# A change to a kernel

A Trainium2 kernel in Tile for eight cores. Each change is traced through the code before it is run; then its result is given, and at the end why.

## The reference

~~~python
import math
import jax, jax.numpy as jnp
from jax import lax
import numpy as np
D_MODEL = 1024
BATCH = 1
SEQ = 1024
DEPTH = 1
CHUNK = 64
D_MIX = D_MODEL
SB_HEADS = 8
SB_HEAD_DIM = 64
D_SB = SB_HEADS * SB_HEAD_DIM
CONV_GROUPS = 8
D_CONV = D_MIX - D_SB
CONV_WIDTH = 3
Q_BLOCK = 128
D_IN_PROJ = 3 * D_SB + 3 * D_CONV
PEER_HEADS = 8
N_KEYS = 128
N_EXPERTS = N_KEYS * N_KEYS
D_KEY = 256
D_HALF = D_KEY // 2
TOPK_HALF = 16
TOPK = 16
TOKEN_BLOCK = 128
EPS = 1e-6
kernel_name = "hymba_stickbreak_shortconv_peer_block"
def _rmsnorm(x, g):
    x32 = x.astype(jnp.float32)
    inv = lax.rsqrt(jnp.mean(x32 * x32, axis=-1, keepdims=True) + EPS)
    return (x32 * inv).astype(x.dtype) * g
def _stick_breaking(q, k, v):
    seq = q.shape[2]
    scale = 1.0 / math.sqrt(q.shape[-1])
    outs = []
    for i in range(seq // Q_BLOCK):
        q0 = i * Q_BLOCK
        kv_len = q0 + Q_BLOCK
        qb = q[:, :, q0:kv_len].astype(jnp.float32)
        kb = k[:, :, :kv_len].astype(jnp.float32)
        vb = v[:, :, :kv_len]
        z = jnp.einsum('bhqd,bhkd->bhqk', qb, kb) * scale
        t_pos = q0 + jnp.arange(Q_BLOCK)
        s_pos = jnp.arange(kv_len)
        mask = s_pos[None, :] < t_pos[:, None]
        log_beta = jax.nn.log_sigmoid(z)
        log_1m = jnp.where(mask, jax.nn.log_sigmoid(-z), 0.0)
        log_stick = lax.cumsum(log_1m, axis=3, reverse=True) - log_1m
        a = jnp.where(mask, jnp.exp(log_beta + log_stick), 0.0)
        outs.append(jnp.einsum('bhqk,bhkd->bhqd', a.astype(vb.dtype), vb))
    return jnp.concatenate(outs, axis=2)
def _short_conv(xc, b_gate, c_gate, conv_w):
    seq = xc.shape[1]
    u = c_gate * xc
    up = jnp.pad(u, ((0, 0), (CONV_WIDTH - 1, 0), (0, 0)))
    y = sum(conv_w[w] * up[:, w:w + seq] for w in range(CONV_WIDTH))
    return b_gate * y
def _peer(h, w_q, sub_keys, expert_u, expert_v):
    bsz, seq, d = h.shape
    tok = h.reshape(bsz * seq, d)
    q = (tok @ w_q).reshape(-1, PEER_HEADS, D_KEY)
    q1, q2 = q[..., :D_HALF], q[..., D_HALF:]
    s1 = jnp.einsum('thd,kd->thk', q1, sub_keys[0]).astype(jnp.float32)
    s2 = jnp.einsum('thd,kd->thk', q2, sub_keys[1]).astype(jnp.float32)
    v1, i1 = lax.top_k(s1, TOPK_HALF)
    v2, i2 = lax.top_k(s2, TOPK_HALF)
    cand_s = (v1[..., :, None] + v2[..., None, :]).reshape(-1, PEER_HEADS, TOPK_HALF * TOPK_HALF)
    cand_i = (i1[..., :, None] * N_KEYS + i2[..., None, :]).reshape(-1, PEER_HEADS, TOPK_HALF * TOPK_HALF)
    top_s, pos = lax.top_k(cand_s, TOPK)
    idx = jnp.take_along_axis(cand_i, pos, axis=-1)
    gate = jax.nn.softmax(top_s, axis=-1).astype(h.dtype)
    n_blk = tok.shape[0] // TOKEN_BLOCK
    xb = tok.reshape(n_blk, TOKEN_BLOCK, d)
    ib = idx.reshape(n_blk, TOKEN_BLOCK, PEER_HEADS, TOPK)
    gb = gate.reshape(n_blk, TOKEN_BLOCK, PEER_HEADS, TOPK)
    def block_fn(args):
        xt, it, gt = args
        u = expert_u[it]
        vv = expert_v[it]
        act = jax.nn.gelu(jnp.einsum('thkd,td->thk', u, xt), approximate=False)
        return jnp.einsum('thk,thkd->td', gt * act, vv)
    out = lax.map(block_fn, (xb, ib, gb))
    return out.reshape(bsz, seq, d)
def setup_float32(seed: int = 0) -> dict:
    key = jax.random.key(0)
    ks = jax.random.split(key, 16)
    f32 = jnp.float32
    def gain(k, n):
        return (1.0 + 0.02 * jax.random.normal(k, (DEPTH, n))).astype(f32)
    return {
        "x": jax.random.normal(ks[0], (BATCH, SEQ, D_MODEL), f32),
        "norm1_g": gain(ks[1], D_MODEL),
        "w_in": jax.random.normal(ks[2], (DEPTH, D_MODEL, D_IN_PROJ), f32) * D_MODEL ** -0.5,
        "q_norm_g": gain(ks[3], SB_HEAD_DIM),
        "k_norm_g": gain(ks[4], SB_HEAD_DIM),
        "conv_w": jax.random.normal(ks[5], (DEPTH, CONV_WIDTH, D_CONV), f32) * CONV_WIDTH ** -0.5,
        "sb_out_g": gain(ks[6], D_SB),
        "conv_out_g": gain(ks[7], D_CONV),
        "w_out": jax.random.normal(ks[8], (DEPTH, D_MIX, D_MODEL), f32) * D_MIX ** -0.5,
        "norm2_g": gain(ks[9], D_MODEL),
        "peer_w_q": jax.random.normal(ks[10], (DEPTH, D_MODEL, PEER_HEADS * D_KEY), f32) * D_MODEL ** -0.5,
        "peer_sub_keys": jax.random.normal(ks[11], (DEPTH, 2, N_KEYS, D_HALF), f32) * D_HALF ** -0.5,
        "peer_u": jax.random.normal(ks[12], (DEPTH, N_EXPERTS, D_MODEL), f32) * D_MODEL ** -0.5,
        "peer_v": jax.random.normal(ks[13], (DEPTH, N_EXPERTS, D_MODEL), f32) * 0.5,
    }
def reference_float32(x, norm1_g, w_in, q_norm_g, k_norm_g, conv_w, sb_out_g, conv_out_g,
              w_out, norm2_g, peer_w_q, peer_sub_keys, peer_u, peer_v):
    bsz, seq, _ = x.shape
    for l in range(DEPTH):
        h = _rmsnorm(x, norm1_g[l])
        proj = h @ w_in[l]
        q, k, v, xc, b_gate, c_gate = jnp.split(
            proj, [D_SB, 2 * D_SB, 3 * D_SB, 3 * D_SB + D_CONV, 3 * D_SB + 2 * D_CONV], axis=-1)
        q = _rmsnorm(q.reshape(bsz, seq, SB_HEADS, SB_HEAD_DIM), q_norm_g[l]).transpose(0, 2, 1, 3)
        k = _rmsnorm(k.reshape(bsz, seq, SB_HEADS, SB_HEAD_DIM), k_norm_g[l]).transpose(0, 2, 1, 3)
        v = v.reshape(bsz, seq, SB_HEADS, SB_HEAD_DIM).transpose(0, 2, 1, 3)
        sb = _stick_breaking(q, k, v).transpose(0, 2, 1, 3).reshape(bsz, seq, D_SB)
        cv = _short_conv(xc, b_gate, c_gate, conv_w[l])
        mixed = jnp.concatenate([_rmsnorm(sb, sb_out_g[l]), _rmsnorm(cv, conv_out_g[l])], axis=-1)
        x = x + mixed @ w_out[l]
        h2 = _rmsnorm(x, norm2_g[l])
        x = x + _peer(h2, peer_w_q[l], peer_sub_keys[l], peer_u[l], peer_v[l])
    return x
_drawn_inputs = setup_float32
def setup_float32(seed=0):
    import zlib
    import numpy as np
    out = dict(_drawn_inputs(seed))
    spreads = {}
    factors = {'q_norm_g': 11.161,
     'k_norm_g': 15.521,
     'conv_out_g': 2.81,
     'sb_out_g': 5.178,
     'norm2_g': 3.55}
    for name, (base, spread) in spreads.items():
        noise = np.random.default_rng([zlib.crc32(name.encode()), seed]).standard_normal(out[name].shape)
        drawn = base * np.exp(spread * noise) if base else spread * noise
        out[name] = __import__('jax').numpy.asarray(drawn.astype(out[name].dtype))
    for name, factor in factors.items():
        out[name] = (out[name] * factor).astype(out[name].dtype)
    return out
def setup_inputs():
    return {k: jnp.asarray(v).astype(jnp.bfloat16) for k, v in setup_float32(0).items()}
def reference(**inputs):
    out = reference_float32(**{k: v.astype(jnp.float32) for k, v in inputs.items()})
    return jax.tree.map(lambda v: v.astype(jnp.bfloat16), out)
~~~

## The kernel

This version passes the check below. Lines that stand in the diff are not repeated here, as marked.

~~~python
from concourse import mybir, bass
AF = mybir.ActivationFunctionType
OP = mybir.AluOpType
AX = mybir.AxisListType
BF = mybir.dt.bfloat16
F16 = mybir.dt.float16
F32 = mybir.dt.float32
I32 = mybir.dt.int32
GROUPS = [list(range(8))]
EPS = 1e-6
KB = 1024
# ... lines 12 to 17 stand in the diff
def kernel(tc, ins, outs):
    nc = tc.nc
    pid = nc.sync.partition_id()
# ... lines 21 to 26 stand in the diff
    with big_cm as big, nrm_cm as nrm, ps_cm as psp:
        def bt(shape, dt, off, name):
            return big.tile(shape, dt, name=name, offset=off)
        turn = {}
# ... lines 31 to 96 stand in the diff
        segs = []
        off = 0
        for a in range(8):
            nb = 16 // (a + 1)
            segs.append((a, off, nb))
            nc.gpsimd.iota(iotc[:, off:off + nb], pattern=[[1, nb]], base=a * 16, channel_multiplier=0)
            off += nb
# ... lines 104 to 265 stand in the diff
            enc = bt([128, 4, 2, 128], I32, 146 * KB, "enc")
            cand = bt([128, 4, 50], F32, 150 * KB, "cand")
            ra = bt([128, 4, 16, 16], BF, 151 * KB, "ra")
            rb = bt([128, 4, 16, 16], F32, 153 * KB, "rb")
            tmp = bt([128, 2, 128], F32, 157 * KB, "tmp")
            for m in range(2):
                qp = ps(name="qp")
                for d in range(8):
                    nc.tensor.matmul(qp[:], wq[:, d, m * 128:(m + 1) * 128], h2T[h][:, :, d, :], start=(d == 0), stop=(d == 7))
                nc.scalar.copy(qT[:, m, :], qp[:])
            vv = nrm.tile([128, 4, 2, 16], F32, name="vv")
            for t in range(4):
                spx = ps([128, 2, 128], F32, "spx")
                for j in range(2):
                    nc.tensor.matmul(spx[:, j, :], qT[:, j, t * 128:(t + 1) * 128], kT[:, j, :], start=True, stop=True)
                nc.vector.scalar_tensor_tensor(enc[:, t], spx[:].bitcast(I32), -128,
                                               iot[:].unsqueeze(1).to_broadcast([128, 2, 128]),
                                               op0=OP.bitwise_and, op1=OP.bitwise_or)
                for j in range(2):
                    ev = enc[:, t, j, :].bitcast(F32)
                    nc.vector.max(vv[:, t, j, 0:8], ev)
                    nc.vector.match_replace(tmp[:, j, :], vv[:, t, j, 0:8], ev, -3.0e38)
                    nc.vector.max(vv[:, t, j, 8:16], tmp[:, j, :])
            ii = nrm.tile([128, 4, 2, 16], I32, name="ii")
            nc.vector.tensor_scalar(ii[:], vv[:].bitcast(I32), 127, None, op0=OP.bitwise_and)
            ib = nrm.tile([128, 4, 2, 16], BF, name="ib")
            nc.vector.tensor_copy(ib[:], ii[:])
            for a, o, nb in segs:
                nc.vector.tensor_tensor(cand[:, :, o:o + nb], vv[:, :, 0, a:a + 1].to_broadcast([128, 4, nb]),
                                        vv[:, :, 1, 0:nb], op=OP.add)
            nc.vector.tensor_tensor(cand[:, :, tail_off:tail_off + 8], vv[:, :, 0, 8:16],
                                    vv[:, :, 1, 0:1].to_broadcast([128, 4, 8]), op=OP.add)
            ci = cand[:].bitcast(I32)
            nc.vector.scalar_tensor_tensor(ci, ci, -256, iotc[:].unsqueeze(1).to_broadcast([128, 4, 50]),
                                           op0=OP.bitwise_and, op1=OP.bitwise_or)
            top = nrm.tile([128, 4, 16], F32, name="top")
            for t in range(4):
                nc.vector.max(top[:, t, 0:8], cand[:, t, :])
                nc.vector.match_replace(tmp[:, 0, 0:50], top[:, t, 0:8], cand[:, t, :], -3.0e38)
                nc.vector.max(top[:, t, 8:16], tmp[:, 0, 0:50])
            pk = nrm.tile([128, 3, 4, 16], F32, name="pk")
            pos = nrm.tile([128, 4, 16], I32, name="pos")
            posb = nrm.tile([128, 4, 16], BF, name="posb")
            for j in range(2):
                if j == 0:
                    nc.vector.tensor_scalar(pos[:], top[:].bitcast(I32), 240, 4, op0=OP.bitwise_and, op1=OP.logical_shift_right)
                else:
                    nc.vector.tensor_scalar(pos[:], top[:].bitcast(I32), 15, None, op0=OP.bitwise_and)
                nc.vector.tensor_copy(posb[:], pos[:])
                for t in range(4):
                    nc.vector.tensor_tensor(ra[:, t], posb[:, t].unsqueeze(1).to_broadcast([128, 16, 16]),
                                            iotm[:, 0:16, :], op=OP.is_equal)
                    nc.vector.tensor_tensor(rb[:, t], ra[:, t], ib[:, t, j, :].unsqueeze(2).to_broadcast([128, 16, 16]), op=OP.mult)
                    nc.vector.tensor_reduce(out=pk[:, j, t, :], in_=rb[:, t].rearrange("p a k -> p k a"), axis=AX.X, op=OP.add)
            ex = nrm.tile([128, 4, 16], F32, name="ex")
            sm = nrm.tile([128, 4], F32, name="sm")
            nc.vector.tensor_tensor(ex[:], top[:], top[:, :, 0:1].to_broadcast([128, 4, 16]), op=OP.subtract)
            nc.scalar.activation(ex[:], ex[:], AF.Exp)
            nc.vector.tensor_reduce(out=sm[:], in_=ex[:], axis=AX.X, op=OP.add)
            nc.vector.reciprocal(sm[:], sm[:])
            nc.vector.tensor_tensor(pk[:, 2], ex[:], sm[:].unsqueeze(2).to_broadcast([128, 4, 16]), op=OP.mult)
            pr = bt([16, 8, 3, TO], F32, 146 * KB, "prsend")
            for j in range(3):
                pp = ps([16, 512], F32, "pp")
                for t in range(4):
                    nc.tensor.transpose(pp[:, t * 128:(t + 1) * 128], pk[:, j, t, :], idf[:])
                nc.scalar.copy(pr[:, :, j, :], pp[:].rearrange("k (s t) -> k s t", s=8))
            po = nrm.tile([128, 3, TO], F32, name="po")
            bcast(po[:], pr[:], rearrange="R k S j t -> S (R k) j t")
            pb = nrm.tile([128, 3, TO], BF, name="pb")
            nc.vector.tensor_copy(pb[:], po[:])
            return pb
        Gr = [bt([128, 8, 16, TO], BF, (128 + 16 * h) * KB, f"Gr{h}") for h in range(NH)]
        def gates(h, pb):
            Gs = bt([128, 8, 16, TO], BF, 112 * KB, "Gs")
            gv = Gs[:].rearrange("p c i t -> p t (c i)")
            for c in range(TO // 16):
                ts = slice(c * 16, c * 16 + 16)
                A = bt([128, 128, 16], BF, (160 + 8 * (c % 2)) * KB, "ohA")
                B = bt([128, 128, 16], BF, (164 + 8 * (c % 2)) * KB, "ohB")
                nc.vector.tensor_tensor(A[:], iotm[:], pb[:, 0, ts].unsqueeze(1).to_broadcast([128, 128, 16]), op=OP.is_equal)
                nc.vector.tensor_tensor(B[:], iotm[:], pb[:, 1, ts].unsqueeze(1).to_broadcast([128, 128, 16]), op=OP.is_equal)
                nc.vector.tensor_tensor(B[:], B[:], pb[:, 2, ts].unsqueeze(1).to_broadcast([128, 128, 16]), op=OP.mult)
                for t4 in range(4):
                    g = ps([128, 4, 128], F32, "g")
                    for i in range(4):
                        t = t4 * 4 + i
# ... lines 353 to 407 stand in the diff
~~~

## The check

Each version is built for the chip and then run in the instruction-level simulator with its race detector on. The run must end, and the outputs must be finite and agree with the reference within bounds. A version can fail by a data race, a semaphore race, a deadlock, NaN or inf, wrong values, a read of memory that it has not written, or a refusal by the build. The simulator fills memory that was never written with NaN and refuses most reads of bytes that still belong to an earlier tile. Tile gives a tile its slot at its first write; tiles of one tag take their slots in the order in which the code first writes them, while other ready work may be reordered; a deadlock over slots is found when the kernel is built.

## Change 1, to the kernel above

~~~diff
--- before.py
+++ after.py
@@ -12,6 +12,7 @@
 NH = 2
 TH = 512
 TO = 64
+BIG = 1.0e30
 def input_shard_spec():
     cores = ("core_a", "core_b", "hbm")
     return {"peer_u": (None, cores, None), "peer_v": (None, cores, None)}
@@ -21,6 +22,7 @@
     pida = nc.scalar.partition_id()
     x = ins["x"][0]
     out = outs[0][0]
+    E = mybir.EngineType
     big_cm = tc.sbuf_pool(name="big", bufs=1)
     nrm_cm = tc.sbuf_pool(name="nrm", bufs=1)
     ps_cm = tc.psum_pool(name="ps", bufs=8)
@@ -31,66 +33,75 @@
         def rt(shape, dt, offs, name):
             turn[name] = turn.get(name, -1) + 1
             return bt(shape, dt, offs[turn[name] % len(offs)], name)
-        def ps(shape=(128, 512), dt=F32, name="b"):
-            return psp.tile(list(shape), dt, name=name, tag="b")
+        def ps(shape=(128, 512), dt=F32, name="b", tag="b"):
+            return psp.tile(list(shape), dt, name=name, tag=tag, bufs=3 if tag == "u" else 5)
         def bcast(dst, src, **kw):
             with tc.collective(replica_groups=GROUPS, shared_outs=[dst], sems=1) as cc:
                 (r,) = cc.sems
                 inc = cc.remote_dma_broadcast_einops(dst, src, remote_sem=r, **kw)
                 cc.wait_inc(r, inc, acquire=[dst])
-        xT = bt([128, 8, 1024], BF, 112 * KB, "xT")
+        def rsqrt(dst, src, scale, tmp):
+            t, a = tmp
+            nc.vector.tensor_scalar(t, src, scale, EPS, op0=OP.mult, op1=OP.add)
+            nc.vector.tensor_scalar(a.bitcast(I32), t.bitcast(I32), 1, None, op0=OP.logical_shift_right)
+            nc.vector.tensor_scalar(dst.bitcast(I32), a.bitcast(I32), -1.0, float(0x5F375A86), op0=OP.mult, op1=OP.add)
+            for _ in range(3):
+                nc.vector.tensor_tensor(a, dst, dst, op=OP.mult)
+                nc.vector.scalar_tensor_tensor(a, a, -0.5, t, op0=OP.mult, op1=OP.mult)
+                nc.vector.scalar_tensor_tensor(dst, a, 1.5, dst, op0=OP.add, op1=OP.mult)
+        g1t = nrm.tile([8, 128], BF, name="g1t")
+        nc.scalar.dma_start(out=g1t[:], in_=ins["norm1_g"][0].rearrange("(a p) -> a p", p=128))
+        xT = [bt([128, 1024], BF, (112 + 2 * d) * KB, f"xT{d}") for d in range(8)]
+        wraw = [bt([128, 2, 6, 64], BF, int(144 + 1.5 * d) * KB, f"wraw{d}") for d in range(0, 8, 2)]
+        wi = ins["w_in"][0].rearrange("(a p) (g c) -> p a g c", p=128, g=6)
         for d in range(8):
-            nc.sync.dma_start_transpose(out=xT[:, d, :], in_=x[:, d * 128:(d + 1) * 128])
-        gt = nrm.tile([20, 128], BF, name="gt")
+            nc.sync.dma_start_transpose(out=xT[d][:], in_=x[:, d * 128:(d + 1) * 128])
+            nc.scalar.dma_start(out=wraw[d // 2][:, d % 2], in_=wi[:, d, :, bass.ds(pida * 64, 64)])
+        gt = nrm.tile([28, 128], BF, name="gt")
         nc.gpsimd.memset(gt[:], 0.0)
-        nc.scalar.dma_start(out=gt[0:8, :], in_=ins["norm1_g"][0].rearrange("(a p) -> a p", p=128))
+        nc.scalar.dma_start(out=gt[0:8, :], in_=ins["norm2_g"][0].rearrange("(a p) -> a p", p=128))
         nc.scalar.dma_start(out=gt[8:16, 0:64], in_=ins["sb_out_g"][0].rearrange("(a p) -> a p", p=64))
         nc.scalar.dma_start(out=gt[8:16, 64:128], in_=ins["conv_out_g"][0].rearrange("(a p) -> a p", p=64))
         nc.scalar.dma_start(out=gt[16:17, 0:64], in_=ins["q_norm_g"][:, :])
         nc.scalar.dma_start(out=gt[16:17, 64:128], in_=ins["k_norm_g"][:, :])
         nc.scalar.dma_start(out=gt[17:20, 64:128], in_=ins["conv_w"][0][:, bass.ds(pida * 64, 64)])
-        wraw = bt([128, 8, 6, 64], BF, 128 * KB, "wraw")
-        wi = ins["w_in"][0].rearrange("(a p) (g c) -> p a g c", p=128, g=6)
-        for d in range(8):
-            nc.scalar.dma_start(out=wraw[:, d], in_=wi[:, d, :, bass.ds(pida * 64, 64)])
         kT = nrm.tile([128, 2, 128], BF, name="keysT")
         for j in range(2):
             nc.sync.dma_start_transpose(out=kT[:, j, :], in_=ins["peer_sub_keys"][0, j])
-        UT = bt([128, 8, 2048], BF, 0, "UT")
-        for d in range(8):
-            nc.sync.dma_start_transpose(out=UT[:, d, :], in_=ins["peer_u"][0][:, d * 128:(d + 1) * 128])
+        xoT = []
+        for h in range(NH):
+            t = bt([128, 8, TO], BF, (144 + h) * KB, f"xoT{h}")
+            for d in range(8):
+                nc.scalar.dma_start(out=t[:, d, :], in_=xT[d][:, bass.ds(pida * TO + h * TH, TO)])
+            xoT.append(t)
         wout = bt([128, 8, 1024], BF, 32 * KB, "wout")
         for half in range(2):
             nc.sync.dma_start(out=wout[half * 64:half * 64 + 64],
                               in_=ins["w_out"][0][half * 512:(half + 1) * 512, :].rearrange("(r p) d -> p r d", p=64))
-        g2b = bt([TO, 1024], BF, 152 * KB, "g2b")
-        nc.sync.dma_start(out=g2b[:], in_=ins["norm2_g"][0].partition_broadcast(TO))
-        xo = []
-        for h in range(NH):
-            t = bt([TO, 1024], BF, (140 + 2 * h) * KB, f"xo{h}")
-            nc.sync.dma_start(out=t[:], in_=x[bass.ds(pid * TO + h * TH, TO), :])
-            xo.append(t)
+        UT = [bt([128, 8, 1024], BF, 16 * KB * e, f"UT{e}") for e in range(2)]
+        def load_u(e):
+            for d in range(8):
+                nc.sync.dma_start_transpose(out=UT[e][:, d, :],
+                                            in_=ins["peer_u"][0][e * 1024:(e + 1) * 1024, d * 128:(d + 1) * 128])
+        load_u(0)
         wq = nrm.tile([128, 8, 256], BF, name="wq")
         nc.sync.dma_start(out=wq[:], in_=ins["peer_w_q"][0].rearrange("(a p) c -> p a c", p=128)[:, :, bass.ds(pid * 256, 256)])
         ones = nrm.tile([128, 128], BF, name="ones")
         nc.vector.memset(ones[:], 1.0)
-        zeros = nrm.tile([128, 128], BF, name="zeros")
-        nc.vector.memset(zeros[:], 0.0)
         blk = nrm.tile([128, 128], BF, name="blk")
         nc.vector.memset(blk[:], 0.0)
         nc.vector.memset(blk[0:64, 0:64], 1.0)
         nc.vector.memset(blk[64:128, 64:128], 1.0)
-        tri = nrm.tile([128, 128], BF, name="tri")
-        nc.gpsimd.affine_select(out=tri[:], in_=ones[:], pattern=[[-1, 128]], base=0,
-                                channel_multiplier=1, compare_op=OP.is_gt, fill=0.0)
-        msk = nrm.tile([128, 128], BF, name="msk")
-        nc.gpsimd.affine_select(out=msk[:], in_=ones[:], pattern=[[1, 128]], base=0,
-                                channel_multiplier=-1, compare_op=OP.is_gt, fill=0.0)
         idb = nrm.tile([128, 128], BF, name="idb")
         nc.gpsimd.affine_select(out=idb[:], in_=ones[:], pattern=[[1, 128]], base=0,
                                 channel_multiplier=-1, compare_op=OP.is_equal, fill=0.0)
+        tri = nrm.tile([128, 128], BF, name="tri")
+        nc.gpsimd.affine_select(out=tri[:], in_=ones[:], pattern=[[-1, 128]], base=0,
+                                channel_multiplier=1, compare_op=OP.is_ge, fill=0.0)
+        hid = nrm.tile([128, 128], BF, name="hid")
+        nc.gpsimd.tensor_scalar(hid[:], tri[:], BIG, None, op0=OP.mult)
         idf = nrm.tile([128, 128], F32, name="idf")
-        nc.vector.tensor_copy(idf[:], idb[:])
+        nc.gpsimd.tensor_copy(idf[:], idb[:])
         iot = nrm.tile([128, 128], I32, name="iot")
         nc.gpsimd.iota(iot[:], pattern=[[1, 128]], base=0, channel_multiplier=0)
         iotc = nrm.tile([128, 50], I32, name="iotc")
@@ -104,162 +115,186 @@
         nc.gpsimd.iota(iotc[:, off:off + 8], pattern=[[16, 8]], base=8 * 16, channel_multiplier=0)
         tail_off = off
         iotm = nrm.tile([128, 128, 16], BF, name="iotm")
-        nc.vector.tensor_copy(iotm[:], iot[:].unsqueeze(2).to_broadcast([128, 128, 16]))
-        sel = nrm.tile([128, 4, 64], BF, name="sel")
-        nc.vector.memset(sel[:], 0.0)
-        for m in range(4):
-            nc.vector.tensor_reduce(out=sel[:, m, 16 * m:16 * m + 16],
-                                    in_=idb[:].rearrange("p (r i) -> p i r", i=16), axis=AX.X, op=OP.max)
-        gp = ps([128, 20], BF, "gp")
-        nc.tensor.transpose(gp[:], gt[:], idb[0:20, 0:20])
-        gc = nrm.tile([128, 20], F32, name="gc")
+        nc.gpsimd.tensor_copy(iotm[:], iot[:].unsqueeze(2).to_broadcast([128, 128, 16]))
+        sel = nrm.tile([128, 4, 128], BF, name="sel")
+        nc.gpsimd.memset(sel[:], 0.0)
+        def fill_sel():
+            nc.vector.tensor_reduce(out=sel[:, 0, 0:16], in_=idb[:].rearrange("p (r i) -> p i r", i=16), axis=AX.X, op=OP.max)
+            for m in range(1, 4):
+                nc.vector.tensor_copy(sel[:, m, 32 * m:32 * m + 16], sel[:, 0, 0:16])
+        epsc = nrm.tile([128, 1], F32, name="epsc")
+        nc.vector.memset(epsc[:], EPS)
+        eps2 = nrm.tile([128, 1], F32, name="eps2")
+        nc.vector.memset(eps2[:], EPS * EPS)
+        g1p = ps([128, 8], BF, "g1p", "u")
+        nc.tensor.transpose(g1p[:], g1t[:], idb[0:8, 0:8])
+        g1c = nrm.tile([128, 8], F32, name="g1c")
+        nc.vector.tensor_copy(g1c[:], g1p[:])
+        N2 = [slice(0, 512), slice(512, 1024)]
+        pj = [[ps(name=f"pj{g}{n}", tag="b" if n == 0 else "u") for n in range(2)] for g in range(3)]
+        sx = [ps(name=f"sx{n}") for n in range(2)]
+        for d in range(8):
+            wg = rt([128, 384], F16, [156 * KB, 157 * KB, 158 * KB], "wg")
+            nc.vector.tensor_scalar(wg[:], wraw[d // 2][:, d % 2].rearrange("p g c -> p (g c)"), g1c[:, d:d + 1], None, op0=OP.mult)
+            sq = rt([128, 1024], BF, [160 * KB, 162 * KB, 164 * KB], "sqx")
+            nc.vector.tensor_tensor(sq[:], xT[d][:], xT[d][:], op=OP.mult)
+            for g in range(3):
+                for n in range(2):
+                    nc.tensor.matmul(pj[g][n][:], wg[:, g * 128:(g + 1) * 128], xT[d][:, N2[n]],
+                                     start=(d == 0), stop=(d == 7))
+            for n in range(2):
+                nc.tensor.matmul(sx[n][:], ones[:], sq[:, N2[n]], start=(d == 0), stop=(d == 7))
+        gp = ps([128, 28], BF, "gp")
+        nc.tensor.transpose(gp[:], gt[:], idb[0:28, 0:28])
+        gc = nrm.tile([128, 28], F32, name="gc")
         nc.vector.tensor_copy(gc[:], gp[:])
         gqk = nrm.tile([128, 1], F32, name="gqk")
         nc.vector.tensor_scalar(gqk[0:64], gc[0:64, 16:17], 0.125, None, op0=OP.mult)
-        nc.vector.tensor_copy(gqk[64:128], gc[64:128, 16:17])
-        wg = bt([128, 8, 384], F16, 134 * KB, "wg")
-        for d in range(8):
-            nc.vector.tensor_scalar(wg[:, d, :], wraw[:, d].rearrange("p g c -> p (g c)"), gc[:, d:d + 1], None, op0=OP.mult)
-        pj = [[ps(name=f"pj{g}{n}") for n in range(2)] for g in range(3)]
-        sx = [ps(name=f"sx{n}") for n in range(2)]
-        for d in range(8):
-            sq = rt([128, 1024], BF, [144 * KB, 146 * KB], "sqx")
-            nc.vector.tensor_tensor(sq[:], xT[:, d, :], xT[:, d, :], op=OP.mult)
-            for g in range(3):
-                for n in range(2):
-                    nc.tensor.matmul(pj[g][n][:], wg[:, d, g * 128:(g + 1) * 128], xT[:, d, n * 512:(n + 1) * 512],
-                                     start=(d == 0), stop=(d == 7))
-            for n in range(2):
-                nc.tensor.matmul(sx[n][:], ones[:], sq[:, n * 512:(n + 1) * 512], start=(d == 0), stop=(d == 7))
-        N2 = [slice(0, 512), slice(512, 1024)]
-        inv = bt([128, 1024], F32, 80 * KB, "inv")
-        inv2 = bt([128, 1024], F32, 84 * KB, "inv2")
-        e2 = bt([128, 1024], F32, 88 * KB, "e2")
-        tq = bt([128, 1024], F32, 92 * KB, "tq")
-        xcs = bt([128, 1024], F32, 96 * KB, "xcs")
-        uu = bt([128, 1024], F32, 100 * KB, "uu")
-        yy = bt([128, 1024], F32, 104 * KB, "yy")
-        bs = bt([128, 1024], F32, 108 * KB, "bs")
-        epsc = nrm.tile([128, 1], F32, name="epsc")
-        nc.vector.memset(epsc[:], EPS)
-        qkT = bt([64, 2, 1024], F16, 154 * KB, "qkT")
+        nc.vector.tensor_scalar(gqk[64:128], gc[64:128, 16:17], -1.0, None, op0=OP.mult)
+        qT, kN, vs, inv, mixed = [], [], [], [], []
+        H = slice(64, 128)
         for n in range(2):
-            s = N2[n]
-            sqk = rt([128, 512], BF, [148 * KB, 149 * KB], "sqk")
+            o4 = 48 * KB + 8 * KB * n
+            sqk = bt([128, 512], BF, (182 + n) * KB, f"sqk{n}")
             nc.scalar.activation(sqk[:], pj[0][n][:], AF.Square)
-            sk = ps(name="sk")
+            e2 = bt([128, 512], F32, o4, f"e2{n}")
+            nc.scalar.activation(e2[:], sx[n][:], AF.Identity, scale=EPS / 1024, bias=eps2[:])
+            iv = bt([128, 512], F32, o4 + 2 * KB, f"inv{n}")
+            nc.scalar.activation(iv[:], sx[n][:], AF.Sqrt, scale=1.0 / 1024, bias=epsc[:])
+            sk = ps(name="sk", tag="b")
             nc.tensor.matmul(sk[:], blk[:], sqk[:], start=True, stop=True)
-            nc.vector.tensor_scalar(e2[:, s], sx[n][:], EPS / 1024, EPS * EPS, op0=OP.mult, op1=OP.add)
-            nc.vector.scalar_tensor_tensor(tq[:, s], sk[:], 1.0 / 64, e2[:, s], op0=OP.mult, op1=OP.add)
-            nc.scalar.activation(tq[:, s], tq[:, s], AF.Ln)
-            nc.scalar.activation(tq[:, s], tq[:, s], AF.Exp, scale=-0.5)
-            nc.vector.scalar_tensor_tensor(qkT[:, 0, s], pj[0][n][0:64], gqk[0:64], tq[0:64, s], op0=OP.mult, op1=OP.mult)
-            nc.vector.scalar_tensor_tensor(qkT[:, 1, s], pj[0][n][64:128], gqk[64:128], tq[64:128, s], op0=OP.mult, op1=OP.mult)
-            nc.scalar.activation(inv[:, s], sx[n][:], AF.Ln, scale=1.0 / 1024, bias=epsc[:])
-            nc.scalar.activation(inv2[:, s], inv[:, s], AF.Exp, scale=-1.0)
-            nc.scalar.activation(inv[:, s], inv[:, s], AF.Exp, scale=-0.5)
-        vT = bt([64, 1024], BF, 150 * KB, "vT")
-        vs = nrm.tile([128, 8, 64], BF, name="vs")
-        for n in range(2):
-            nc.vector.tensor_tensor(vT[:, N2[n]], pj[1][n][0:64], inv[0:64, N2[n]], op=OP.mult)
-        vp = ps([128, 8, 64], BF, "vp")
-        for j in range(8):
-            nc.tensor.transpose(vp[:, j, :], vT[:, j * 128:(j + 1) * 128], idb[0:64, 0:64])
-        nc.vector.tensor_copy(vs[:], vp[:])
-        mixed = [nrm.tile([128, TH], BF, name=f"mixed{h}") for h in range(NH)]
-        def conv():
-            H = slice(64, 128)
-            for n in range(2):
-                s = N2[n]
-                nc.vector.tensor_tensor(xcs[H, s], pj[1][n][H], inv2[H, s], op=OP.mult)
-                nc.vector.tensor_tensor(uu[H, s], pj[2][n][H], xcs[H, s], op=OP.mult)
-                nc.vector.tensor_tensor(bs[H, s], pj[2][n][0:64], inv[0:64, s], op=OP.mult)
-            nc.vector.tensor_scalar(yy[H, :], uu[H, :], gc[H, 19:20], None, op0=OP.mult)
-            nc.vector.scalar_tensor_tensor(yy[H, 1:1024], uu[H, 0:1023], gc[H, 18:19], yy[H, 1:1024], op0=OP.mult, op1=OP.add)
-            nc.vector.scalar_tensor_tensor(yy[H, 2:1024], uu[H, 0:1022], gc[H, 17:18], yy[H, 2:1024], op0=OP.mult, op1=OP.add)
-            for h in range(NH):
-                nc.vector.tensor_tensor(mixed[h][H, :], yy[H, N2[h]], bs[H, N2[h]], op=OP.mult)
-        l2 = bt([128, 8, 512], F32, 160 * KB, "l2")
+            tq = bt([128, 512], F32, o4 + 4 * KB, f"tq{n}")
+            nc.vector.scalar_tensor_tensor(tq[:], sk[:], 1.0 / 64, e2[:], op0=OP.mult, op1=OP.add)
+            nc.scalar.activation(tq[:], tq[:], AF.Sqrt)
+            nc.vector.reciprocal(iv[:], iv[:])
+            nc.vector.reciprocal(tq[:], tq[:])
+            q = bt([64, 512], F16, (176 + n) * KB, f"qT{n}")
+            k = bt([64, 512], F16, (178 + n) * KB, f"kN{n}")
+            nc.vector.scalar_tensor_tensor(k[:], pj[0][n][64:128], gqk[64:128], tq[64:128], op0=OP.mult, op1=OP.mult)
+            nc.vector.scalar_tensor_tensor(q[:], pj[0][n][0:64], gqk[0:64], tq[0:64], op0=OP.mult, op1=OP.mult)
+            vT = bt([64, 512], BF, (180 + n) * KB, f"vT{n}")
+            nc.vector.tensor_tensor(vT[:], pj[1][n][0:64], iv[0:64], op=OP.mult)
+            vp = ps([128, 4, 64], BF, "vp")
+            for j in range(4):
+                nc.tensor.transpose(vp[:, j, :], vT[:, j * 128:(j + 1) * 128], idb[0:64, 0:64])
+            v = bt([128, 4, 64], BF, 116 * KB + 512 * n, f"vs{n}")
+            nc.scalar.copy(v[:], vp[:])
+            qT.append(q); kN.append(k); vs.append(v); inv.append(iv)
+            mixed.append(bt([128, TH], BF, (114 + n) * KB, f"mixed{n}"))
+        uu = [bt([128, 514], F32, 160 * KB + 2112 * n, f"uu{n}") for n in range(2)]
+        def conv(n):
+            o4 = 164 * KB + 512 + 4 * KB * n
+            xcs = bt([128, 512], F32, o4, f"xcs{n}")
+            bs = bt([128, 512], F32, o4 + 2 * KB, f"bs{n}")
+            u = uu[n]
+            nc.vector.tensor_tensor(xcs[H], pj[1][n][H], inv[n][H], op=OP.mult)
+            nc.vector.tensor_tensor(xcs[H], xcs[H], inv[n][H], op=OP.mult)
+            nc.vector.tensor_tensor(u[H, 2:514], pj[2][n][H], xcs[H], op=OP.mult)
+            nc.vector.tensor_tensor(bs[H], pj[2][n][0:64], inv[n][0:64], op=OP.mult)
+            if n == 0:
+                nc.gpsimd.memset(u[H, 0:2], 0.0)
+            else:
+                nc.gpsimd.tensor_copy(u[H, 0:2], uu[0][H, 512:514])
+            y = xcs
+            nc.gpsimd.tensor_scalar(y[H], u[H, 2:514], gc[H, 19:20], None, op0=OP.mult)
+            for w in (1, 0):
+                tp = bt([128, 512], F32, (150 + 2 * w) * KB, f"tap{n}{w}")
+                nc.gpsimd.tensor_scalar(tp[H], u[H, w:512 + w], gc[H, 17 + w:18 + w], None, op0=OP.mult)
+                nc.gpsimd.tensor_tensor(y[H], y[H], tp[H], op=OP.add)
+            nc.gpsimd.tensor_tensor(mixed[n][H, :], y[H], bs[H], op=OP.mult)
+        l2 = [bt([128, 512], F32, (96 + 2 * j) * KB, f"l2{j}") for j in range(8)]
         def attention(q):
             nj = 4 * q + 4
-            t1 = 512 * (q + 1)
             S = None
+            Cs = {}
             cols = {}
             for j in range(nj - 1, -1, -1):
-                lo = max(512 * q, 128 * j)
-                N = t1 - lo
-                c0 = lo - 512 * q
+                c0 = max(0, 128 * j - 512 * q)
+                N = 512 - c0
                 cols[j] = (c0, N)
-                z = ps(name="z")
-                nc.tensor.matmul(z[:, :N], qkT[:, 1, j * 128:(j + 1) * 128], qkT[:, 0, lo:t1], start=True, stop=True)
-                sp = rt([128, 512], BF, [80 * KB, 81 * KB, 82 * KB], "sp")
-                nc.scalar.activation(sp[:, c0:512], z[:, :N], AF.Softplus)
-                nc.scalar.activation(l2[:, j, c0:512], z[:, :N], AF.Softplus, scale=-1.0)
-                if j >= 4 * q:
-                    nc.vector.tensor_tensor(sp[:, c0:c0 + 128], sp[:, c0:c0 + 128], msk[:], op=OP.mult)
+                diag = j >= 4 * q
+                kj = kN[j // 4][:, (j % 4) * 128:(j % 4) * 128 + 128]
+                z = ps(name="z", tag="u" if q == 0 else "b")
+                nc.tensor.matmul(z[:, :N], kj, qT[q][:, c0:512], start=True, stop=not diag)
+                if diag:
+                    nc.tensor.matmul(z[:, 0:128], idb[:], hid[:], start=False, stop=True)
+                sp = rt([128, 512], F16, [128 * KB, 129 * KB, 130 * KB], "sp")
+                nc.scalar.activation(sp[:, c0:512], z[:, :N], AF.Softplus, scale=-1.0)
                 C = ps(name="C")
-                nc.tensor.matmul(C[:, :N], tri[:], sp[:, c0:512], start=True, stop=(S is None))
+                nc.tensor.matmul(C[:, :N], kj, qT[q][:, c0:512], start=True, stop=False)
+                if diag:
+                    nc.tensor.matmul(C[:, 0:128], idb[:], hid[:], start=False, stop=False)
+                nc.tensor.matmul(C[:, :N], tri[:], sp[:, c0:512], start=False, stop=(S is None))
                 if S is not None:
                     nc.tensor.matmul(C[:, c0p - c0:N], ones[:], S[:, c0p:512], start=False, stop=True)
-                nc.vector.tensor_tensor(l2[:, j, c0:512], l2[:, j, c0:512], C[:, :N], op=OP.add)
+                if q == 0:
+                    Cs[j] = C[:, :N]
+                else:
+                    nc.vector.tensor_copy(l2[j][:, :N], C[:, :N])
+                    Cs[j] = l2[j][:, :N]
                 if j > 0:
+                    S2 = rt([128, 512], BF, [131 * KB, 132 * KB, 133 * KB], "S")
                     if S is None:
-                        S = sp
+                        nc.vector.tensor_copy(S2[:, c0:512], sp[:, c0:512])
                     else:
-                        S2 = rt([128, 512], BF, [83 * KB, 84 * KB, 85 * KB], "S")
                         if c0p > c0:
                             nc.vector.tensor_copy(S2[:, c0:c0p], sp[:, c0:c0p])
                         nc.vector.tensor_tensor(S2[:, c0p:512], sp[:, c0p:512], S[:, c0p:512], op=OP.add)
-                        S = S2
+                    S = S2
                     c0p = c0
-            o = ps(name="o")
-            nc.tensor.matmul(o[0:64, :], zeros[:, 0:64], vs[:].rearrange("p a b -> p (a b)"), start=True, stop=False)
-            for j in range(nj - 1, -1, -1):
+            o = ps(name="o", tag="u" if q == 0 else "b")
+            for j in range(nj):
                 c0, N = cols[j]
-                a = rt([128, 512], BF, [86 * KB, 87 * KB, 88 * KB], "a")
-                nc.scalar.activation(a[:, c0:512], l2[:, j, c0:512], AF.Exp, scale=-1.0)
-                if j >= 4 * q:
-                    nc.vector.tensor_tensor(a[:, c0:c0 + 128], a[:, c0:c0 + 128], msk[:], op=OP.mult)
-                nc.tensor.matmul(o[0:64, c0:512], vs[:, j, :], a[:, c0:512], start=False, stop=(j == 0))
+                a = rt([128, 512], BF, [134 * KB, 135 * KB, 136 * KB], "a")
+                nc.scalar.activation(a[:, c0:512], Cs[j], AF.Exp, scale=-1.0)
+                nc.tensor.matmul(o[0:64, c0:512], vs[j // 4][:, j % 4, :], a[:, c0:512], start=(j == 0), stop=(j == nj - 1))
             nc.vector.tensor_copy(mixed[q][0:64, :], o[0:64, :])
-        gout_done = []
         def scale_wout():
             for r in range(8):
-                nc.vector.tensor_scalar(wout[:, r, :].bitcast(F16), wout[:, r, :], gc[:, 8 + r:9 + r], None, op0=OP.mult) \
-                    if False else nc.vector.tensor_scalar(wout[:, r, :], wout[:, r, :], gc[:, 8 + r:9 + r], None, op0=OP.mult)
+                nc.gpsimd.tensor_scalar(wout[:, r, :], wout[:, r, :], gc[:, 8 + r:9 + r], None, op0=OP.mult)
         h2T = [bt([128, 8, 8, TO], BF, (64 + 8 * h) * KB, f"h2T{h}") for h in range(NH)]
-        x1 = [nrm.tile([TO, 1024], F32, name=f"x1_{h}") for h in range(NH)]
+        x1n = [bt([128, 1024], F32, (176 + 4 * h) * KB, f"x1n{h}") for h in range(NH)]
+        x1q = bt([128, 8, 4, 32], F32, 184 * KB, "x1p")
+        nc.gpsimd.memset(x1q[:], 0.0)
+        x1p = [x1q, x1q]
         def post(h):
-            mr = bt([128, 8, TO], BF, 96 * KB, "mr")
+            t = "u" if h == 0 else "b"
+            mr = bt([128, 8, TO], BF, 137 * KB, "mr")
             bcast(mr[:], mixed[h][:].rearrange("p (s t) -> p s t", s=8), rearrange="R p S t -> S p R t")
-            msq = bt([128, 8, TO], BF, 97 * KB, "msq")
+            msq = bt([128, 8, TO], BF, 138 * KB, "msq")
             nc.vector.tensor_tensor(msq[:], mr[:], mr[:], op=OP.mult)
-            mp = ps(name="mp")
+            mp = ps(name="mp", tag=t)
             for r in range(8):
                 nc.tensor.matmul(mp[:, :TO], blk[:], msq[:, r, :], start=(r == 0), stop=(r == 7))
-            im = nrm.tile([128, TO], F32, name="im")
-            nc.scalar.activation(im[:], mp[:, :TO], AF.Ln, scale=1.0 / 512, bias=epsc[:])
-            nc.scalar.activation(im[:], im[:], AF.Exp, scale=-0.5)
-            mn = bt([128, 8, TO], F16, 98 * KB, "mn")
-            nc.vector.tensor_tensor(mn[:], mr[:], im[:].unsqueeze(1).to_broadcast([128, 8, TO]), op=OP.mult)
-            xp = [ps(name=f"xp{n}") for n in range(2)]
-            for r in range(8):
-                for n in range(2):
-                    nc.tensor.matmul(xp[n][0:TO, :], mn[:, r, :], wout[:, r, N2[n]], start=(r == 0), stop=(r == 7))
+            im = nrm.tile([128, 3, TO], F32, name="im")
+            rsqrt(im[:, 0], mp[:, :TO], 1.0 / 512, (im[:, 1], im[:, 2]))
+            mn = bt([128, 8, TO], F16, 139 * KB, "mn")
+            nc.vector.tensor_tensor(mn[:], mr[:], im[:, 0].unsqueeze(1).to_broadcast([128, 8, TO]), op=OP.mult)
+            xp = ps([128, 8, TO], F32, name="xp", tag=t)
+            for d in range(8):
+                for r in range(8):
+                    nc.tensor.matmul(xp[:, d, :], wout[:, r, d * 128:(d + 1) * 128], mn[:, r, :], start=(r == 0), stop=(r == 7))
+            x1 = bt([128, 8, TO], F32, 140 * KB, "x1")
+            nc.vector.tensor_tensor(x1[:], xp[:], xoT[h][:], op=OP.add)
+            xs = bt([128, 8, TO], BF, 142 * KB, "xs")
+            nc.vector.tensor_tensor(xs[:], x1[:], x1[:], op=OP.mult)
+            np_ = ps(name="np", tag=t)
+            for d in range(8):
+                nc.tensor.matmul(np_[:, :TO], ones[:], xs[:, d, :], start=(d == 0), stop=(d == 7))
+            nc.gpsimd.tensor_copy(x1p[h][:, :, :, 0:16], x1[:].rearrange("p d (m i) -> p d m i", m=4))
+            iv2 = nrm.tile([128, 3, TO], F32, name="iv2")
+            rsqrt(iv2[:, 0], np_[:, :TO], 1.0 / 1024, (iv2[:, 1], iv2[:, 2]))
+            xg = bt([128, 8, TO], F32, 112 * KB, "xg")
+            nc.gpsimd.tensor_tensor(xg[:], x1[:], gc[:, 0:8].unsqueeze(2).to_broadcast([128, 8, TO]), op=OP.mult)
+            ho = bt([128, 8, TO], BF, 143 * KB, "ho")
+            nc.vector.tensor_tensor(ho[:], xg[:], iv2[:, 0].unsqueeze(1).to_broadcast([128, 8, TO]), op=OP.mult)
+            bcast(h2T[h][:], ho[:], repeat="R p a t -> S p R a t")
+        def x1_natural(h):
             for n in range(2):
-                nc.vector.tensor_tensor(x1[h][:, N2[n]], xp[n][0:TO, :], xo[h][:, N2[n]], op=OP.add)
-            h2 = bt([TO, 1024], BF, 100 * KB, "h2")
-            s2 = nrm.tile([TO, 1], F32, name="s2")
-            nc.scalar.activation(h2[:], x1[h][:], AF.Square, accum_out=s2[:])
-            nc.scalar.activation(s2[:], s2[:], AF.Ln, scale=1.0 / 1024, bias=epsc[0:TO])
-            nc.scalar.activation(s2[:], s2[:], AF.Exp, scale=-0.5)
-            nc.vector.scalar_tensor_tensor(h2[:], x1[h][:], s2[:], g2b[:], op0=OP.mult, op1=OP.mult)
-            hp = ps([128, 8, TO], BF, "hp")
-            for d in range(8):
-                nc.tensor.transpose(hp[:, d, :], h2[:, d * 128:(d + 1) * 128], idb[0:TO, 0:TO])
-            ho = bt([128, 8, TO], BF, 99 * KB, "ho")
-            nc.vector.tensor_copy(ho[:], hp[:])
-            bcast(h2T[h][:], ho[:], repeat="R p a t -> S p R a t")
+                xt = ps([128, 4, 128], F32, name="xt")
+                for d in range(4):
+                    nc.tensor.transpose(xt[:, d, :], x1p[h][:, n * 4 + d].rearrange("p m i -> p (m i)"), idf[:])
+                nc.scalar.copy(x1n[h][:, N2[n]], xt[:].rearrange("p a b -> p (a b)"))
         prs = [None] * NH
         def router(h):
             qT = bt([128, 2, 512], F16, 144 * KB, "qT")
@@ -353,55 +388,66 @@
                         nc.tensor.matmul(g[:, i, :], B[:, :, t], A[:, :, t], start=True, stop=True)
                     nc.scalar.copy(gv[:, c * 16 + t4 * 4:c * 16 + t4 * 4 + 4, :], g[:])
             bcast(Gr[h][:], Gs[:], rearrange="R p S i t -> S p R i t")
-        W = [bt([128, 16, TH], BF, (80 + 16 * h) * KB, f"W{h}") for h in range(NH)]
+        W = [[bt([128, TH], BF, (80 + 16 * h + i) * KB, f"W{h}_{i}") for i in range(16)] for h in range(NH)]
         def up(h):
             for i in range(16):
-                u = ps(name="u")
+                u = ps(name="u", tag="u")
                 for d in range(8):
-                    nc.tensor.matmul(u[:], UT[:, d, i * 128:(i + 1) * 128], h2T[h][:, :, d, :].rearrange("p r (m t) -> p m r t", t=16), start=(d == 0), stop=(d == 7))
-                nc.scalar.activation(W[h][:, i, :], u[:], AF.Gelu)
+                    nc.tensor.matmul(u[:], UT[i // 8][:, d, (i % 8) * 128:(i % 8 + 1) * 128],
+                                     h2T[h][:, :, d, :].rearrange("p r (m t) -> p m r t", t=16), start=(d == 0), stop=(d == 7))
+                nc.scalar.activation(W[h][i][:], u[:], AF.Gelu)
         def weigh(h):
             for i in range(16):
-                wv = W[h][:, i, :].rearrange("p (m r t) -> p m r t", m=4, r=8)
+                wv = W[h][i][:].rearrange("p (m r t) -> p m r t", m=4, r=8)
                 nc.vector.tensor_tensor(wv, wv, Gr[h][:, :, i, :].rearrange("p r (m t) -> p m r t", t=16), op=OP.mult)
         def down(h, V):
-            part = bt([128, 4, 1024], BF, 64 * KB, "part")
-            rcv = bt([128, 4, 1024], BF, 72 * KB, "rcv")
-            fin = bt([TO, 1024], BF, 160 * KB, "fin")
             for m in range(4):
-                yp = [ps(name=f"yp{n}") for n in range(2)]
-                for i in range(16):
-                    lw = W[h][:, i, m * 128:(m + 1) * 128]
-                    for n in range(2):
-                        nc.tensor.matmul(yp[n][:], lw, V[:, i, N2[n]], start=(i == 0), stop=(i == 15))
+                part = bt([128, 1024], BF, (64 + 2 * m) * KB, f"part{m}")
+                rcv = bt([128, 1024], BF, (72 + 2 * m) * KB, f"rcv{m}")
                 for n in range(2):
-                    nc.scalar.copy(part[:, m, N2[n]], yp[n][:])
-            bcast(rcv[:], part[:], rearrange="R (S i) m d -> S (R i) m d")
-            for n in range(2):
-                fp = ps(name="fp")
-                for m in range(4):
-                    nc.tensor.matmul(fp[0:TO, :], sel[:, m, :], rcv[:, m, N2[n]], start=(m == 0), stop=(m == 3))
-                nc.vector.tensor_tensor(fin[:, N2[n]], fp[0:TO, :], x1[h][:, N2[n]], op=OP.add)
-            fall = bt([TO, 8, 1024], BF, (112 if h == 0 else 128) * KB, f"fall{h}")
-            bcast(fall[:], fin[:], repeat="R p d -> S p R d")
-            nc.sync.dma_start(out=out[h * TH:(h + 1) * TH, :].rearrange("(r p) d -> p r d", p=TO), in_=fall[:])
-        conv()
+                    yp = ps(name=f"yp{n}", tag="u")
+                    for i in range(16):
+                        nc.tensor.matmul(yp[:], W[h][i][:, m * 128:(m + 1) * 128], V[i // 4][:, i % 4, N2[n]],
+                                         start=(i == 0), stop=(i == 15))
+                    if n == 0:
+                        nc.scalar.copy(part[:, N2[n]], yp[:])
+                    else:
+                        nc.vector.tensor_copy(part[:, N2[n]], yp[:])
+                bcast(rcv[:], part[:], rearrange="R (S i) d -> S (R i) d")
+                q = slice(32 * m, 32 * m + 16)
+                fin = bt([128, 1024], BF, (16 + 2 * (4 * h + m)) * KB, f"fin{h}{m}")
+                for n in range(2):
+                    fp = ps(name="fp")
+                    nc.tensor.matmul(fp[:], sel[:, m, :], rcv[:, N2[n]], start=True, stop=True)
+                    nc.vector.tensor_tensor(fin[q, N2[n]], fp[q, :], x1n[h][q, N2[n]], op=OP.add)
+                fall = bt([128, 8, 1024], BF, (112 if (m + h) % 2 == 0 else 0) * KB, f"fall{h}{m}")
+                bcast(fall[q], fin[q], repeat="R p d -> S p R d")
+                nc.sync.dma_start(out=out[h * TH:(h + 1) * TH, :].rearrange("(r k p) d -> p k r d", p=16, k=4)[:, m],
+                                  in_=fall[q])
+        with tc.manual_schedule(engines={E.Activation}):
+            attention(0)
+        conv(0)
         scale_wout()
-        attention(0)
         post(0)
-        attention(1)
+        x1_natural(0)
+        load_u(1)
+        conv(1)
+        with tc.manual_schedule(engines={E.Activation}):
+            attention(1)
         post(1)
+        x1_natural(1)
+        V = [bt([128, 4, 1024], BF, (32 + 8 * q) * KB, f"V{q}") for q in range(4)]
+        vsrc = ins["peer_v"][0].rearrange("(g p) d -> p g d", p=128)
+        for q in range(4):
+            nc.sync.dma_start(out=V[q][:], in_=vsrc[:, q * 4:q * 4 + 4])
+        fill_sel()
         pb0 = router(0)
         gates(0, pb0)
         up(0)
         pb1 = router(1)
         gates(1, pb1)
         up(1)
-        V = bt([128, 16, 1024], BF, 32 * KB, "V")
-        vsrc = ins["peer_v"][0].rearrange("(g p) d -> p g d", p=128)
-        for q in range(4):
-            nc.sync.dma_start(out=V[:, q * 4:q * 4 + 4], in_=vsrc[:, q * 4:q * 4 + 4])
         weigh(0)
+        weigh(1)
         down(0, V)
-        weigh(1)
         down(1, V)
~~~

### Trace

1. Hunks in order.
- Header: `BIG`, `E`. `ps` splits PSUM into tag "b" (5 banks) and tag "u" (3). New helper `rsqrt`.
- Loads: `xT` in eight tiles (112–128 KB), `wraw` in four (144–154.5), `xoT` at 144/145, `UT` in two halves, `gt` 28 rows.
- Constants: `tri` now `is_ge`, new `hid`, `sel` 128 wide, `eps2`.
- Projection: per-`d` `wg`, `g1p` in "u", `pj` split over tags, `gp` after the loop.
- Norms by Sqrt and `reciprocal`; k negated; `conv(n)` on GpSimd.
- Attention: mask by matmul, C in PSUM for q=0, manual ACT order.
- Post: transposed residual, `x1p`, `x1n`.
- Tail: per-`i` W tiles, per-`m` exchange, output by 16-partition strips, reordered calls.

2. PSUM count: 5 + 3 = 8 banks. `g1p` takes u; `pj01`, `pj11` the others; `pj21` waits for `g1p`, freed by the copy to `g1c`, which `wg` needs anyway. Tag b holds pj00, pj10, pj20, sx0, sx1.

3. Does `gp` deadlock? It needs a b bank while all five are full, and q/k reading pj00 need `gqk`, which comes from `gp`. But sx0 is read only by the `e2` and `iv` activations, which need no `gc`. They free sx0, then `gp` and `sk` follow. Slots come from a free pool: the old `sk` likewise had to wait on sx readers written after it.

4. `attention(0)` keeps four C banks alive until the `a` exponentials. At that point pj10 and pj20 may still sit in b, leaving 3 banks. The fourth needs `conv(0)`'s DVE reads, written later. Those reads need only `pj`, `inv` and bytes at 160–168.5 KB (old `sqx`), with no use of attention's result, so they can go ahead. In u, pj11 and pj21 wait for `conv(1)`; pj01 leaves one bank, enough for successive z, o, mp, xp, np.

5. `xoT0` (144–145 KB) is first written, in code order, before `wg` reads `wraw[0]` (144–145.5). Its slot waits for wraw0's release, which depends on all of wraw0's accessors. Those need `g1c`, built from `g1t`, loaded before. No cycle.

6. `x1n[0]` is 4096 bytes at 176–180 KB, exactly over qT0, qT1, kN0, kN1. `x1_natural(0)` stands before `attention(1)`, which still reads kN. So its two `nc.scalar.copy` wait until attention(1) has made its last reads of qT and kN, holding two b banks in `xt`. Three remain for z, C, o: enough, since C is copied to `l2` for q=1. It would lock only if the manual block also pinned earlier ACT work ahead of it; the printed lines show an order requested over the block's ACT instructions. That is the riskiest scheduling point. `x1q` is free again after the PE transposes, which do not need x1n.

7. SBUF: the big pool ends at 184 + 4 = 188 KB = 192512 bytes. nrm: wq 4096, iotm 4096, sel 1024, keysT/idf/iot 1536, seven 256-byte tiles 1792, im and iv2 1536, router tiles 4112, iotc and small ones about 400: roughly 18.6 KB decimal. The sum is near 211200 against about 212,800. It fits, by under 2 KiB.

8. Attention algebra. k is negated, so z = −z_true, and Softplus(scale=−1) gives softplus(z_true). `hid[s,t]` is 1e30 for s ≥ t, so masked sp is 0 and masked exp(−C) is 0; nothing reaches inf. `tri[p,m]` is 1 for p ≥ m, so C = −z + the inclusive suffix sum, and exp(−C) = exp(log_beta + log_stick). Trips for q=0: j=3 has c0=384, N=128; j=2 c0=256, N=256; j=0 c0=0, N=512. The S term covers `C[:, c0p - c0:N]`, with matching widths. `o` starts at j=0 with all 512 columns, so its written-bits cover the later partial adds.

9. Accuracy question: z − sp now cancels with sp rounded to F16. With the gains 11.161 and 15.521, z has a spread near 173; at 128–256 the fp16 step is 0.125, so a dominant weight can be off by up to about 6 percent, rms near 4. The earlier code kept softplus(−z) in fp32. This reaches x1 at about 3 percent and then the router. The bound is not printed; this remains the main value risk, not a demonstrated failure.

10. Conv: `u[H, w:512+w]` is u at t+w−2, with `gc` column 17+w; column 19 takes t. The halo for n=1 copies `uu[0][H, 512:514]`, and n=0 is zeroed. GpSimd operands are all SBUF. v, xc, b, c slices match the split order.

11. `rsqrt`: the shift is on int32 bits, then −1·a + magic in fp32 loses only low bits; three Newton steps restore accuracy. The Trainium skill's VectorE page says integer operands are exact only below 2^24, which costs a seed of this kind little. `iv`/`tq` are sqrt then reciprocal, with eps terms as before.

12. Post: `xp[:, d, :]` runs eight groups one after another in a bank; a later start clears bits, not data, as the Trainium skill's PSUM page states, and earlier groups are finished. `x1p` pads each 16 tokens to 32, zeros in 16:32 from the memset, so the transpose puts strip m at partitions 32m. `sel[:, m, 32m:32m+16]` matches, and `fin[q]`, `x1n[q]`, `fp[q]` share it. `fill_sel` precedes `down`.

13. Tail bytes: `part`/`rcv` 64–80 KB over h2T, `fin` 16–32 over UT1, `fall` at 112 or 0 over Gs or UT0, V 32–64 over wout and norm scratch. All earlier users finish before, and remote writes go through `shared_outs`. Only strips written are read. The output index (r k p)[m] agrees with W's (m r t) column order.

14. All transposing DMAs stay on sync. Weighed: no certain fault. The riskiest access is the x1n0 write over kN, closed by the release on all of kN's accessors; next is the fp16 softplus. A pass is expected, with modest confidence.

Verdict before the run: it passes the check (chance of passing: 60 in 100).

### Result

The version gave wrong values.

~~~text
AssertionError: relative error 4.305200e-02 > 2e-2
assert 0.043051998894117496 < 0.02
~~~

## Trying a fix

Step 9 of the trace found this fault. The relative error 4.305200e-02 against the limit 2e-2 fits F16 `sp` cancelling against the `kj` product in `C`. The repair here supplies the rounding residue of `sp` to `C`; S needs none, since a large S makes the weight vanish.

~~~diff
--- before.py
+++ after.py
@@ -219,10 +219,15 @@
                 if diag:
                     nc.tensor.matmul(z[:, 0:128], idb[:], hid[:], start=False, stop=True)
+                sf = rt([128, 512], F32, [80 * KB, 82 * KB, 84 * KB], "sf")
+                nc.scalar.activation(sf[:, c0:512], z[:, :N], AF.Softplus, scale=-1.0)
                 sp = rt([128, 512], F16, [128 * KB, 129 * KB, 130 * KB], "sp")
-                nc.scalar.activation(sp[:, c0:512], z[:, :N], AF.Softplus, scale=-1.0)
+                nc.vector.tensor_copy(sp[:, c0:512], sf[:, c0:512])
+                sl = rt([128, 512], F16, [86 * KB, 87 * KB, 88 * KB], "sl")
+                nc.vector.tensor_tensor(sl[:, c0:512], sf[:, c0:512], sp[:, c0:512], op=OP.subtract)
                 C = ps(name="C")
                 nc.tensor.matmul(C[:, :N], kj, qT[q][:, c0:512], start=True, stop=False)
                 if diag:
                     nc.tensor.matmul(C[:, 0:128], idb[:], hid[:], start=False, stop=False)
+                nc.tensor.matmul(C[:, :N], tri[:], sl[:, c0:512], start=False, stop=False)
                 nc.tensor.matmul(C[:, :N], tri[:], sp[:, c0:512], start=False, stop=(S is None))
                 if S is not None:
~~~

`sf` keeps softplus in fp32, and `sp` plus `sl` carry it to roughly fp32 accuracy, so the cancellation leaves a negligible error while `C` stays in PSUM. The new tiles lie at 80 to 89 KB, used otherwise only by `W`, first written in `up`; the pool's end does not move and no bank is added. The remaining risk is a second value error that this one hid, or a changed schedule that meets a slot deadlock; both look smaller than the fault cured. Chance of passing: 82 in 100.

The patched version passed the check.

The run confirms that supplying the residue of `sp` brings the error within the bound; it gives no new error figure, and the patched version was not run on a chip. The patch cures the fault and keeps the fused sum in `C`. It gives up a direct F16 write of `sp`: each block gains two VectorE operations, one matmul and two tiles. By the algebra, multiplying `sl` by `idb` instead of `tri` would also restore the own term; that form was not run.

## Why change 1 failed

An absolute error in `C` becomes a relative error of the same size in exp(−C). So a large softplus that must cancel against an unrounded score has to be carried to a small absolute error. The rule comes from the code's dtypes and the reference; the F16 rounding would harm a chip's result as well. Before the change `tri` was strict, so `sp` carried only other keys, whose sum is small wherever the weight matters, and the own term was a separate F32 softplus in `l2`.

The trace in hindsight. Step 9 reached the line and the size, then let the matter go with "The bound is not printed; this remains the main value risk", and step 14 ranked it below a slot reuse that the release already closed. An error estimated at several percent of dominant weights, next to a preceding form that avoided it by an F32 softplus, was reason enough to forecast a failure from the printed gains and dtypes, without an exact bound.

Step 8 gives the formula as algebra, and as algebra it equals the reference; the rounding of `sp` is taken up in step 9. Its "C = −z + the inclusive suffix sum" slips a sign: by its own "z = −z_true" the term is z, that is −z_true. Step 4 labels the bytes at 160–168.5 KB as old `sqx`, but `sqx` ends at 166 KB; no earlier tile lies on the bytes above it, so the conclusion stands. The "about 3 percent" at x1 in step 9 was asserted without derivation. The byte sum in step 7 holds: a recount gives 211,060 bytes unpadded and 211,200 with each tile padded to 32 bytes, against about 212,800. The patched version passed with the residue of `sp` as its only addition, so no second value fault was hidden at this bound.

To carry over. When a rewrite makes a small exponent the difference of two large terms, as here a raw score and its softplus, compare the storage step of each term at its actual size with the absolute error that the exponent may have.
